# A change to a kernel

A Trainium2 kernel in Tile. Each change is traced through the code before it is run; then its result is given, and at the end why.

## The inputs

From the reference program:

~~~python
D_MODEL = 1024
BATCH = 1
SEQ = 512
DEPTH = 2
GRID_W = 64
CTX_LEN = 256
N_MIXERS = 3
N_RET = len(range(0, DEPTH, N_MIXERS))
N_HG = len(range(1, DEPTH, N_MIXERS))
N_M2 = len(range(2, DEPTH, N_MIXERS))
NORM_EPS = 1e-6
RET_HEADS = 4
RET_DK = D_MODEL // RET_HEADS
RET_DV = 2 * RET_DK
RET_PROJ = 2 * RET_HEADS * RET_DK + 2 * RET_HEADS * RET_DV
RET_CHUNK = 64
ROPE_BASE = 10000.0
HG_DK = 128
HG_HEADS = D_MODEL // HG_DK
HG_PROJ = 5 * D_MODEL
HG_CHUNK = 32
M2_DINNER = 2 * D_MODEL
M2_HEADDIM = 64
M2_HEADS = M2_DINNER // M2_HEADDIM
M2_GROUPS = 4
M2_HPG = M2_HEADS // M2_GROUPS
M2_DSTATE = 128
M2_CONV_DIM = M2_DINNER + 2 * M2_GROUPS * M2_DSTATE
M2_PROJ = M2_DINNER + M2_CONV_DIM + 2 * M2_HEADS
M2_CONV_W = 3
M2_CHUNK = 64
FFN_HIDDEN = 2816
FFN_CONV_W = 3
kernel_name = 'hybrid_ret_hgrn2_ssd_prefix_dit'
~~~

The reference program's inputs, by name, type and shape:

~~~text
x: float32 [1, 512, 1024]
c: float32 [1, 1024]
ctx: float32 [1, 256, 1024]
c_ctx: float32 [1024]
ada_w: float32 [2, 1024, 6144]
ada_b: float32 [2, 6144]
norm_g: float32 [2, 4, 1024]
ret_w_in: float32 [1, 1024, 6144]
ret_w_out: float32 [1, 2048, 1024]
ret_decay: float32 [1, 2, 4]
ret_gn: float32 [1, 2048]
hg_w_in: float32 [1, 1024, 5120]
hg_w_out: float32 [1, 1024, 1024]
hg_lb: float32 [2, 1024]
hg_gn: float32 [1, 1024]
m2_w_in: float32 [0, 1024, 5184]
m2_w_out: float32 [0, 2048, 1024]
m2_conv_w: float32 [0, 3, 3072]
m2_conv_b: float32 [0, 3072]
m2_dt_bias: float32 [0, 2, 32]
m2_a_log: float32 [0, 2, 32]
m2_d: float32 [0, 32]
m2_gn: float32 [0, 2048]
ffn_w_up: float32 [2, 1024, 5632]
ffn_conv_w: float32 [2, 3, 2816]
ffn_conv_b: float32 [2, 2816]
ffn_w_down: float32 [2, 2816, 1024]
~~~

## The kernel

This version passes the check below. Parts that the changes do not touch are left out, as marked.

~~~python
from collections import deque
from contextlib import ExitStack
import numpy as np
import concourse.bass as bass
import concourse.tile as tile
from concourse import mybir
F32 = mybir.dt.float32
F32R = mybir.dt.float32r
U8 = mybir.dt.uint8
AF = mybir.ActivationFunctionType
ALU = mybir.AluOpType
P = 128
D = 1024
NF = 8
TL = 512
TC = 256
T = TL + TC
W = 256
EPS = 1e-6
FT = 22
TINY = 1e-37
LAT = slice(0, TL)
CTX = slice(TL, T)
# ... lines 24 to 29 stand in the diff
        pool = lambda name, **kw: es.enter_context(tc.tile_pool(name=name, bufs=1, **kw))
        self.cp = pool("const")
        self.wp = pool("weights")
        self.up = pool("acts")
        self.dp = pool("scratch", space=bass.MemoryType.DRAM)
        self.pm = pool("psum", space=bass.MemoryType.PSUM)
    def acc(self, name, n=512):
        return self.pm.tile([P, 512], F32, tag="mm", name=name, bufs=6)[:, :n]
    def sml(self, name, n=512):
        return self.pm.tile([P, 512], F32, tag="sc", name=name, bufs=2)[:, :n]
    def const(self, name, dt=F32, pool=None, eng=None):
        ap = self.t[name]
        tl = (pool or self.cp).tile(list(ap.shape), dt, name="c_" + name)
        (eng or self.nc.scalar).dma_start(tl, ap)
        return tl
    def split(self, hi, lo, raw, eng=None):
        self.nc.scalar.activation(hi, raw, AF.Copy)
        (eng or self.nc.vector).tensor_tensor(lo, raw, hi.bitcast(F32), ALU.subtract)
    def wraw(self, srcs, kn, n, name):
        raw = self.wp.tile([P, kn, n], F32, tag="raw", name="r" + name, bufs=2)
        o = 0
        for s in srcs:
            self.nc.sync.dma_start(raw[:, :, o : o + s.shape[2]], s)
            o += s.shape[2]
        return raw
    def weights(self, srcs, kn, n, name, eng=None):
        raw = self.wraw(srcs if isinstance(srcs, list) else [srcs], kn, n, name)
        hi = self.wp.tile([P, kn, n], F32R, tag="hi", name="h" + name, bufs=2)
        lo = self.wp.tile([P, kn, n], F32R, tag="lo", name="l" + name, bufs=2)
        step = 1 if n == 512 else 2
        for k in range(0, kn, step):
            ks = slice(k, k + step)
            self.split(hi[:, ks], lo[:, ks], raw[:, ks], eng)
        return hi, lo
    def mm3g(self, outs, ks):
        nc = self.nc
        n = 3 * len(ks)
        for o, s in outs:
            i = 0
            for lh, ll, rh, rl in ks:
                for a, b in ((lh, rh), (lh, rl), (ll, rh)):
                    nc.tensor.matmul(o, a, b[:, s], start=(i == 0), stop=(i == n - 1))
                    i += 1
                yield 3 * o.shape[1]
    def mm3(self, outs, ks):
        for _ in self.mm3g(outs, ks):
            pass
# ... lines 77 to 85 stand in the diff
        return r
    def setup(self):
        nc, cp = self.nc, self.cp
        cT = self.const("cT", eng=nc.sync)
        self.fold, self.ada_b, self.norm_g, self.sel = (self.const(c) for c in ("fold", "ada_b", "norm_g", "sel"))
        self.rsel, self.ident = self.const("rsel"), self.const("ident")
        self.ones = cp.tile([P, P], F32, name="ones")
        nc.vector.memset(self.ones, 1.0)
        self.sc = cp.tile([P, NF, 32], F32, name="sc")
        nc.vector.memset(self.sc, 0.0)
        nc.scalar.activation(self.sc[:, :, 0:2], cT, AF.Silu)
        nc.vector.tensor_scalar(self.norm_g, self.norm_g, -0.5 / D, None, ALU.mult)
        self.mod = [cp.tile([P, 6, NF, 2], F32, name=f"mod{i}") for i in range(2)]
        self.rows = cp.tile([P, 2, 256], F32, name="rows")
        self.eps = cp.tile([P, 1], F32, name="eps")
        nc.vector.memset(self.eps, EPS)
        self.mv = {}
        self.gains = {k: self.dp.tile([2, D], F32, name=f"gain{k[0]}{k[1]}") for k in ((0, 2), (0, 5), (1, 2), (1, 5))}
        self.fill, self.acc_due, self.fin_due = deque(), None, None
    def small_params(self, tmp):
        nc, cp = self.nc, self.cp
        dec = self.const("ret_decay", eng=nc.sync)
        mk = lambda nm: cp.tile([P, 8], F32, name="lg_" + nm)
        x = tmp("lgs")
        nx, e, z, z2, s, w = (x[:, 8 * j : 8 * j + 8] for j in range(6))
        self.ret_lg, self.ret_nlg = mk("lg"), mk("nlg")
# ... lines 112 to 116 left out
        nc.vector.tensor_tensor(w, nx, w, ALU.subtract)
        nc.vector.scalar_tensor_tensor(e, w, 1.0, e, ALU.add, ALU.mult)
        nc.vector.tensor_scalar(w, e, 2.0, None, ALU.add)
# ... lines 120 to 134 left out
        mk = lambda nm: cp.tile([P, NF], F32, name="lb_" + nm)
# ... lines 136 to 147 left out
    def ada_mm(self, nm, raw, c):
        nc = self.nc
        rows = self.rows[:, c % 2]
        ps = self.sml("ada" + nm, 256)
# ... lines 152 to 164 left out
    def ada_now(self, i, s, c, big):
        nm = f"{i}_{s}_{c}"
        raw = big([P, NF, 256], F32, "rada" + nm)
# ... lines 168 to 170 left out
        rows = self.ada_mm(nm, raw, c)
# ... lines 172 to 178 left out
    def ada(self, i, s, spread=False):
        nc = self.nc
        scr = self.dp.tile([1 if spread else 4, 2, D], F32, name=f"ascr{i}_{s}")
        rows = self.rows
        load = lambda c: self.wraw([self.ada_src(i, s, c)], NF, 256, f"ada{i}_{s}_{c}")
        def part(c):
            rw = self.ada_mm(f"{i}_{s}_{c}", load(c), c)
            for v in range(2):
                nc.scalar.dma_start(scr[:, v, c * 256 : c * 256 + 256], rw[v:P:32, :])
# ... lines 188 to 235 left out
        ps = self.sml(f"adag{i}_{s}", P)[0:16]
# ... lines 237 to 246 left out
    def filler(self, n):
        for _ in range(n):
            if self.fill:
                self.fill.popleft()()
            elif self.acc_due:
                self.acc_due()
                self.acc_due = None
            elif self.fin_due:
                self.fin_due()
                self.fin_due = None
# ... lines 257 to 267 left out
        return self.up.tile(shape, dt, tag="u", name=name, bufs=4)
    def new_u(self, name):
        return [self.ubuf([P, 4, T], F32R, f"u{name}{j}") for j in range(4)]
    def uhl(self, u, k, s=ALL):
        return u[k // 4][:, k % 4, s], u[2 + k // 4][:, k % 4, s]
    def norm_in(self, nm, chunk, hsrc, mods, u, big, tmp, late):
        nc = self.nc
        t0, v = chunk
        cs = slice(t0, t0 + W)
        pair = lambda x, p: x[:, 2 * p : 2 * p + 2]
        hx = big([P, NF + 4, W], F32, "hc" + nm)
        yield "new"
        hc, sums = hx[:, :NF], hx[:, NF:]
        nc.sync.dma_start(hc, hsrc.rearrange("(f p) t -> p f t", p=P)[:, :, cs])
        yield "dma"
        for p in range(4):
            q = pair(sums, p // 2) if p % 2 == 0 else tmp(f"qh{p}{nm}").rearrange("p (a t) -> p a t", a=2)
            nc.scalar.activation(q, pair(hc, p), AF.Square)
            if p % 2:
                nc.vector.tensor_tensor(pair(sums, p // 2), pair(sums, p // 2), q, ALU.add)
        yield "sq_h"
        ps = self.sml(f"npsh{nm}", W)
        nc.vector.tensor_tensor(pair(sums, 0), pair(sums, 0), pair(sums, 1), ALU.add)
        self.colsum(ps, [sums[:, j] for j in range(2)])
        r = tmp(f"rh{nm}")
        rb = self.rstd(r[:, :W], r[:, W:], ps, D).unsqueeze(1).broadcast_to([P, 2, W])
        yield "norm_h"
        for p in range(4):
            (nc.gpsimd if p > 1 else nc.vector).tensor_tensor(pair(hc, p), pair(hc, p), rb, ALU.mult)
        yield "unit"
        A = mods()
        for p in range(4):
            uu = [pair(u[j + p // 2][:, :, cs], p % 2) for j in (0, 2)]
            for f in range(2):
                x, a = hc[:, 2 * p + f], A[:, 2 * p + f, v : v + 1]
                nc.scalar.activation(uu[0][:, f], x, AF.Copy, scale=a)
                nc.vector.scalar_tensor_tensor(uu[1][:, f], x, a, uu[0][:, f].bitcast(F32), ALU.mult, ALU.subtract)
            yield f"u{p}"
        for p in range(4):
            self.modulate(pair(hc, p), pair(A, p), pair(late(), p), v)
            self.split(*(pair(u[j + p // 2][:, :, cs], p % 2) for j in (0, 2)), pair(hc, p))
        yield "late"
    def handover(self, nm, y, hsrc, gain, mods, u, hdst, nb, big, tmp):
        nc = self.nc
        per = y[0].shape[1]
        hx = [big([P, 3, D], F32, f"hx{nm}{j}") for j in range((nb + 2) // 3)]
        if nb % 3:
            g = hx[-1][:, 2:3]
# ... lines 316 to 365 stand in the diff
            for x in g:
                if x == label:
                    break
    def modulate(self, x, A, B, v):
        for f in range(2):
            self.nc.gpsimd.tensor_scalar(x[:, f], x[:, f], A[:, f, v : v + 1], B[:, f, v : v + 1], ALU.mult, ALU.add)
    def evac(self, y, b, c, ps, first):
        per = y[0].shape[1]
        dst = y[b // per][:, b % per, c * 512 : c * 512 + 512]
        if first:
            self.nc.scalar.activation(dst, ps, AF.Copy)
# ... lines 377 to 442 stand in the diff
        wi = self.t["ret_w_in"].rearrange("(k p) n -> p k n", p=P)
        A = [self.ada_now(0, 1, c, big) for c in range(4)]
        B = [self.ada_now(0, 0, c, big) for c in range(4)]
        h = [self.norm_in(f"in{ci}", ch, self.t["hT"], lambda: self.modvec(0, "A1"), u, big, tmp,
                          lambda: self.mod[0][:, 0]) for ci, ch in enumerate(BOTH)]
        def go(*gs):
            for g in gs:
                next(g, None)
        ws = [None, None]
        def lw(z):
            raw = self.wraw([wi[:, :, 1024 * z : 1024 * z + 256]], NF, 256, f"rl{z}")
            hi = self.wp.tile([P, NF, 256], F32R, tag="hi", name=f"hrl{z}", bufs=2)
            lo = self.wp.tile([P, NF, 256], F32R, tag="lo", name=f"lrl{z}", bufs=2)
            ws[z] = (hi, lo)
            yield
            for k in range(0, NF, 2):
                ks = slice(k, k + 2)
                self.split(hi[:, ks], lo[:, ks], raw[:, ks], None if z == 0 and k > 2 else nc.gpsimd)
                yield
        w0, w1 = lw(0), lw(1)
        to, (h0, h1, h2) = self.to, h
        go(*A)
        for g in h:
            to(g, "new")
        go(*B)
        with self.tc.manual_schedule(engines={mybir.EngineType.Activation}):
            go(A[0], A[0], A[1])
            to(h0, "dma")
            go(A[1], A[0])
            to(h0, "sq_h")
            go(A[1])
            to(h0, "norm_h", "unit")
            go(A[2], A[2], A[3], w0, A[3], A[2])
# ... lines 476 to 488 left out
        bx = tmp("bx", 256).rearrange("p (k m) -> p k m", m=32)
        wb = [self.cp.tile([P, 2, 2], F32, name=f"wb{z}") for z in range(2)]
        def wbias(z):
            ps = self.sml(f"wb{z}", 256)
            for n, w in enumerate(ws[z]):
# ... lines 494 to 497 left out
            rows = self.rows[:, z]
            nc.scalar.activation(rows, ps, AF.Copy)
            yield
            pt = self.sml(f"wbt{z}", 4)
            for m in range(2):
                nc.tensor.matmul(pt[:, 2 * m : 2 * m + 2], rows[:, m * P : m * P + P], self.fold, start=True, stop=True)
# ... lines 504 to 506 left out
            yield
        wbs = [wbias(z) for z in range(2)]
        def split_b():
            nc.vector.memset(bx, 0.0)
            nc.vector.tensor_copy(bx[:, :, 0:2], bs)
        def each(ps):
            for j in range(4):
                epi(j, ps[j], wb[j // 2][:, j % 2])
        hooks = {
            (0, 1): lambda: to(h1, "norm_h", "unit"),
            (0, 2): lambda: (to(h1, "u3"), to(h2, "norm_h", "unit"), go(B[0])),
            (0, 3): lambda: (go(B[1], B[0]), extra()),
            (1, 0): lambda: (go(B[2], B[1]), to(h2, "u3")),
            (1, 1): lambda: go(B[3], B[2]),
            (1, 2): lambda: (go(B[3]), split_b(), to(h0, "late")),
            (1, 3): lambda: go(wbs[0]),
# ... lines 523 to 529 stand in the diff
        nc, t, tc = self.nc, self.t, self.tc
        wi = t["ret_w_in"].rearrange("(k p) n -> p k n", p=P)
        wo = t["ret_w_out"].rearrange("(k p) n -> p k n", p=P)
        es = ExitStack()
        rp = es.enter_context(tc.tile_pool(name="ret", bufs=1))
        big = lambda s, dt, n: rp.tile(s, dt, tag="b", name=n, bufs=7)
        tmp = lambda n, w=TL, dt=F32: rp.tile([P, TL], dt, tag="t", name=n, bufs=7)[:, :w]
        ogd = [self.dp.tile([P, 4, T], F32, name=f"ogd{h}") for h in range(3)]
        def strips(h):
            T1 = rp.tile([P, 896], F32, tag="T1", name=f"T1_{h}")
            T2 = rp.tile([P, 640], F32, tag="T2", name=f"T2_{h}")
            gf, ngb = self.ret_lg[:, h : h + 1], self.ret_nlg[:, 4 + h : 5 + h]
            def piece(dst, base, g, mask):
                w = dst.shape[1]
                nc.gpsimd.iota(dst, [[1, w]], base=base, channel_multiplier=-1, allow_small_or_imprecise_dtypes=True)
                nc.scalar.activation(dst, dst, AF.Exp, scale=g)
                if mask:
                    nc.gpsimd.affine_select(dst, dst, [[mask, w]], ALU.is_ge, 0.0, base=mask * base,
                                            channel_multiplier=-mask)
            for dst, n, bf, bb, m in ((T1, 448, -384, -384, 1), (T2, 320, 128, -640, 0)):
                for o in range(0, dst.shape[1], n):
                    s = slice(o, o + n)
                    tb = tmp(f"tb{h}{n}{o}", n)
                    piece(dst[:, s], o + bf, gf, m)
                    piece(tb, o + bb, ngb, -m)
                    nc.gpsimd.tensor_tensor(dst[:, s], dst[:, s], tb, ALU.add)
            return T1, T2
        def proj(col0, ncols, name, epi):
            for c in range(0, ncols, 256):
                wh, wl = self.weights(wi[:, :, col0 + c : col0 + c + 256], NF, 256, f"{name}{c}")
                for m in range(2):
                    pl, pc = self.acc(f"{name}l{c}{m}"), self.acc(f"{name}c{c}{m}", TC)
                    ms = slice(m * P, m * P + P)
                    self.mm3([(pl, LAT), (pc, CTX)],
# ... lines 564 to 567 left out
        def rot(X, h, which, j, pl, wb=None):
# ... lines 569 to 580 left out
        def flat(X, h, which, j, pc, wb=None):
# ... lines 582 to 590 left out
        def qk(h):
            X = [big([P, 2, 2, T], F32R, f"qk{which}_{h}") for which in range(2)]
# ... lines 593 to 595 left out
            for which in range(2):
                proj(which * 1024 + h * 256, 256, f"qk{which}_{h}_",
                     lambda j, pl, pc, which=which: epi(which, j, pl, pc))
            return X
        def vproj(h):
            vh, vl = big([P, 6, 512], F32R, f"vh{h}"), big([P, 6, 512], F32R, f"vl{h}")
            c0 = 2048 + h * 512
            ws = [self.weights(wi[:, 4 * c : 4 * c + 4, c0 : c0 + 512], 4, 512, f"v{h}_{c}", None if h or c else nc.gpsimd)
                  for c in range(2)]
            def mm(ps, s, c):
                ss = slice(s * P, s * P + P)
                for k in range(4):
                    uh, ul = self.uhl(u, 4 * c + k, ss)
                    wh, wl = ws[c][0][:, k], ws[c][1][:, k]
# ... lines 610 to 612 left out
            def tok(s, ps=None):
# ... lines 614 to 618 left out
                sm = rp.tile([P, 2], F32, tag="vs", name=f"vs{h}_{s}", bufs=2)
# ... lines 620 to 624 left out
            pss = [self.acc(f"v{h}_{s}") for s in range(2)] if h == 0 else [None] * 2
# ... lines 626 to 632 left out
        def attend(h, q, k, v, T1, T2):
# ... lines 634 to 673 left out
            def squares(ts, width):
                sq = [tmp(f"sq{h}{width}{d}", width) for d in range(4)]
# ... lines 676 to 688 left out
            def step(i):
# ... lines 690 to 696 left out
        def gate(h, on):
            og = [big([P, 4, T], F32R, f"og{j}_{h}") for j in range(2)] if h == 3 else None
            late = []
            def epi(m, pl, pc):
# ... lines 701 to 705 left out
                def rest():
                    for sg, s in sgs:
                        nc.vector.scalar_tensor_tensor(on[:, m, s], sg, self.ret_gn[:, h * 4 + m : h * 4 + m + 1],
                                                       on[:, m, s], ALU.mult, ALU.mult)
                    if og:
                        self.split(og[0][:, m], og[1][:, m], on[:, m])
# ... lines 712 to 722 left out
        with tc.manual_schedule(engines={mybir.EngineType.SP}):
# ... lines 724 to 729 left out
            def part(j, ps, wb):
                (rot if ps.shape[1] == TL else flat)(X0, 0, j // 2, j % 2, ps, wb)
# ... lines 732 to 735 left out
        st = strips(0)
        q, k = X0
        v = vproj(0)
        for h in range(4):
            on = attend(h, q, k, v, *st)
            if h < 3:
                st = strips(h + 1)
# ... lines 743 to 751 left out
        for h in range(3):
            alloc = self.ubuf if h < 2 else big
            ogs.append([alloc([P, 4, T], F32R, f"ogr{j}_{h}") for j in range(2)])
            for k in range(4):
                self.split(ogs[h][0][:, k], ogs[h][1][:, k], ogf[h][:, k])
        ogs.append(og)
        y = [big([P, 3, D], F32, f"yr{j}") for j in range(2)]
        for c in range(2):
            outs = [self.acc(f"wo{c}{b}") for b in range(6)]
            for h in range(3):
                wh, wl = self.weights(wo[:, 4 * h : 4 * h + 4, c * 512 : c * 512 + 512], 4, 512, f"wo{c}{h}")
                for b, ps in enumerate(outs):
                    for k in range(4):
                        xh, xl = (ogs[h][z][:, k, b * P : b * P + P] for z in range(2))
                        for z, (l, r) in enumerate(((xh, wh), (xh, wl), (xl, wh))):
                            nc.tensor.matmul(ps, l, r[:, k], start=(h == 0 and k == 0 and z == 0),
                                             stop=(h == 2 and k == 3 and z == 2))
                    if h == 2:
                        self.evac(y, b, c, ps, True)
                self.filler(1 + (h == 1))
        self.ada_end()
        w = [self.weights(wo[:, 12:16, c * 512 : c * 512 + 512], 4, 512, f"wot{c}") for c in range(2)]
        outs = self.tail(w, lambda k: (og[0][:, k], og[1][:, k]), y, 6, lambda nb: mk(nb, y, big, tmp), nxt)
        es.close()
# ... lines 776 to 784 stand in the diff
        wd = t["ffn_w_down"][i].rearrange("(k p) n -> p k n", p=P)
        both = nb == 6
        width = T if both else TL
        toks = [LAT, CTX] if both else [LAT]
        es = ExitStack()
        fp = es.enter_context(self.tc.tile_pool(name=f"ffn{i}", bufs=1))
        cw, cb = self.const("conv_w", pool=fp), self.const("conv_b", pool=fp)
        big = lambda s, dt, n: fp.tile(s, dt, tag="b", name=n, bufs=7)
        banks = lambda: [(self.acc(f"f{self.uid()}", s.stop - s.start), s) for s in toks]
        def conv(mt, pa):
            c = fp.tile([P, T], F32, tag="c", name=f"c{i}{mt}", bufs=4)
            w = lambda j: cw[:, i, j, mt : mt + 1]
            for ps, s in pa:
                nc.scalar.activation(c[:, s], ps, AF.Identity, bias=cb[:, i, mt : mt + 1], scale=w(1))
                L = 64 if s is LAT else TC
                c3 = c[:, s].rearrange("p (r l) -> p r l", l=L)
                p3 = ps.rearrange("p (r l) -> p r l", l=L)
                nc.vector.scalar_tensor_tensor(c3[:, :, 1:], p3[:, :, : L - 1], w(0), c3[:, :, 1:],
                                               ALU.mult, ALU.add)
                nc.vector.scalar_tensor_tensor(c3[:, :, : L - 1], p3[:, :, 1:], w(2), c3[:, :, : L - 1],
                                               ALU.mult, ALU.add)
            nc.scalar.activation(c[:, :width], c[:, :width], AF.Gelu_apprx_tanh)
            return c
        def gated(c, pv, hi, lo):
            for ps, s in pv:
                nc.vector.tensor_tensor(c[:, s], ps, c[:, s], ALU.mult)
            self.split(hi, lo, c[:, :width])
        tmp = lambda n: fp.tile([P, T], F32, tag="c", name=n, bufs=4)[:, :TL]
        sizes = (6, 6, 6, 4)
        gts, y = [], []
        def gview(k, part):
            gt = gts[part]
            if k >= 4 and len(gt) == 2:
                gt.append(big([P, 4, T], F32R, f"gt{i}{part}2"))
            v = lambda hl: (gt[hl][:, k] if k < 4 else gt[2][:, hl * 2 + k - 4])[:, :width]
            return v(0), v(1)
        def down(part):
# ... lines 822 to 824 left out
            for c in range(2):
                outs = [self.acc(f"f{self.uid()}") for _ in range(nb)]
                for k1 in range(0, nt, 3):
                    wh, wl = self.weights(wd[:, k0 + k1 : k0 + k1 + 3, c * 512 : c * 512 + 512], 3, 512,
                                          f"d{i}{part}{c}{k1}")
                    for b, ps in enumerate(outs):
                        for k in range(3):
                            xh, xl = (z[:, b * P : b * P + P] for z in gview(k1 + k, part))
                            for z, (l, r) in enumerate(((xh, wh), (xh, wl), (xl, wh))):
                                nc.tensor.matmul(ps, l, r[:, k], start=(k1 + k == 0 and z == 0),
                                                 stop=(k1 + k == nt - 1 and z == 2))
                        if k1 + 3 == nt:
                            self.evac(y, b, c, ps, part == 0)
                self.filler(1)
        unit = 0
        for part, nt in enumerate(sizes):
            gts.append([big([P, 4, T], F32R, f"gt{i}{part}{j}") for j in range(2)])
            for pr in range(nt // 2):
# ... lines 843 to 846 left out
                else:
                    wa = self.weights(wu[:, :, m0 * P : m0 * P + 256], NF, 256, f"ua{i}_{m0}")
                    wv = self.weights(wu[:, :, FT * P + m0 * P : FT * P + m0 * P + 256], NF, 256, f"uv{i}_{m0}")
                    for m in range(2):
                        ms = slice(m * P, m * P + P)
                        pa, pv = banks(), banks()
                        self.mm3(pa, [(wa[0][:, k, ms], wa[1][:, k, ms], *self.uhl(u, k)) for k in range(NF)])
                        c = conv(m0 + m, pa)
                        self.mm3(pv, [(wv[0][:, k, ms], wv[1][:, k, ms], *self.uhl(u, k)) for k in range(NF)])
                        gated(c, pv, *gview(2 * pr + m, part))
                        self.filler(1)
                unit += 1
                if part and pr == 0:
                    down(part - 1)
        if nxt is None:
            self.ada_end()
        w = [self.weights(wd[:, FT - 4 : FT, c * 512 : c * 512 + 512], 4, 512, f"dt{i}{c}") for c in range(2)]
        outs = self.tail(w, lambda k: gview(k, 3), y, nb, lambda nb: mk(nb, y, big, tmp), nxt)
# ... lines 865 to 875 stand in the diff
        wo = t["hg_w_out"].rearrange("(k p) n -> p k n", p=P)
        es = ExitStack()
        hp = es.enter_context(tc.tile_pool(name="hgrn", bufs=1))
        ies = ExitStack()
        ip = ies.enter_context(tc.tile_pool(name="heads", bufs=1))
        tl = lambda shape, tag, name, bufs: ip.tile(shape, F32, tag=tag, name=name, bufs=bufs)
        tmp = lambda n, w=TL: hp.tile([P, TL], F32, tag="t", name=n, bufs=8)[:, :w]
        mf = tl([P, 7, P], "L", "mf", 3)
        nc.scalar.dma_start(mf, t["masks"])
        masks = hp.tile([P, 7, P], U8, name="masks")
        nc.vector.tensor_copy(masks, mf)
        ident = self.ident
        half = lambda n: hp.tile([P, 4, TL], F32, tag="og", name=n, bufs=2)
        og = [half(f"hog{j}") for j in range(2)]
# ... lines 890 to 892 left out
        def vpart(h, ss):
            if not ss[0]:
                vs[h] = (self.weights(wi[:, :, 3072 + P * h : 3072 + P * h + 256], NF, 256, f"hv{h}"), [])
            (wh, wl), out = vs[h]
            for s in ss:
                ps = self.acc(f"hv{h}{s}", 256)
                yield from self.mm3g([(ps, ALL)], [(*self.uhl(u, k, slice(s * P, s * P + P)), wh[:, k], wl[:, k])
                                                   for k in range(NF)])
                out.append(tl([P, 256], "v", f"hv{h}{s}", 9))
                nc.scalar.activation(out[-1], ps, AF.Copy)
        def project(h, z, outs=None, between=()):
            AK = hp.tile([P, 2, 2, T], F32, tag="AK", name=f"AK{h}", bufs=2)
            A, K = AK[:, 0], AK[:, 1]
            oml, lb = self.oml[:, h : h + 1], self.lb[:, h : h + 1]
            z.update(A=A, K=K)
            done = 0
            for j, k in ((1, 2), (0, 4)):
# ... lines 910 to 916 stand in the diff
                    else:
                        ms = slice(m * P, m * P + P)
                        o = [(self.acc(f"hp{self.uid()}"), LAT)]
                        if j:
                            o.append((self.acc(f"hp{self.uid()}", TC), CTX))
                        yield from self.mm3g(o, [(wh[:, k_, ms], wl[:, k_, ms], *self.uhl(u, k_)) for k_ in range(NF)])
                    done += 1
                    if j:
                        for ps, s in o:
                            nc.scalar.activation(A[:, m, s], ps, AF.Sigmoid)
                            nc.scalar.activation(K[:, m, s], ps, AF.Sigmoid, scale=-1.0)
                        nc.gpsimd.tensor_scalar(A[:, m], A[:, m], oml, lb, ALU.mult, ALU.add)
                    else:
                        s, ps = tmp(f"qg{h}{m}"), o[0][0]
# ... lines 931 to 936 left out
        def attend(h, z):
            A, K, q, g = z["A"], z["K"], z["q"], z["g"]
            v = lambda n: vs[h - h % 2][1][n][:, (h % 2) * P : (h % 2) * P + P]
            k0 = tmp(f"k0{h}")
            nc.gpsimd.tensor_tensor(k0, K[:, 0, LAT], K[:, 1, LAT], ALU.add)
            Q = tl([P, 2, TL], "Q", f"Q{h}", 2)
            nc.vector.tensor_tensor(Q[:, 0], q, A[:, 0, LAT], ALU.mult)
            nc.gpsimd.tensor_tensor(Q[:, 1], q, A[:, 1, LAT], ALU.mult)
            tots, cur = [A], A
            for li in range(7):
                n = T >> (li + 1)
                nt = tl([P, 2, n], f"T{li}", f"T{li}_{h}", 1 if li < 6 else 2)
                pr = cur.rearrange("p d (n l) -> p d n l", l=2)
                nc.gpsimd.tensor_tensor(nt, pr[:, :, :, 0], pr[:, :, :, 1], ALU.mult)
# ... lines 951 to 954 left out
            for n in range(4):
                for b in range(2):
                    rows = slice(64 * b, 64 * b + 64)
# ... lines 958 to 960 left out
            for b in range(2):
                rows = slice(64 * b, 64 * b + 64)
                nc.vector.tensor_tensor(DG[rows, :, rows], n4(ps)[rows, :, rows],
                                        ident[rows, rows].unsqueeze(1).broadcast_to([64, 4, 64]), ALU.mult)
            for li in range(7):
# ... lines 966 to 974 left out
                for X, d, hd in ((K, 0, 0), (K, 1, 1), (Q, 0, 1), (Q, 1, 0)):
                    nb = X.shape[2] // (2 * hh)
# ... lines 977 to 981 left out
                for n in range(4):
                    for b in range(2):
                        rows, cols = (slice(64 * z, 64 * z + 64) for z in (b, b ^ x))
                        nc.tensor.matmul(ck(ps, n)[rows, cols], ck(L[:, 0], n)[:, rows], ck(L[:, 1], n)[:, cols],
                                         start=True, stop=True, tile_position=(0, 64 * b))
                for b in range(2):
                    rows, cols = (slice(64 * z, 64 * z + 64) for z in (b, b ^ x))
# ... lines 989 to 992 left out
            order = ((4, 5, 0, 1, 2, 3), (5, 4, 3, 2, 1, 0))
# ... lines 994 to 1002 left out
            for d in range(2):
                st = tl([P, P], "s0", f"s0{h}{d}", 2)
# ... lines 1005 to 1067 left out
        for _ in chain(project(0, z, outs0), vpart(0, range(3))):
# ... lines 1069 to 1086 left out
        outs = self.tail(w, lambda k: (gh[1][:, k], gh[3][:, k]), y, 4, lambda nb: mk(nb, y, big, tmp), nxt, 1)
        es.close()
        return outs
    def run(self):
        with self.tc.manual_schedule(engines={mybir.EngineType.PE}):
            self.body()
# ... lines 1093 to 1101 left out
            def mk(nb, y, big, tmp):
                mods = lambda: (self.modvec(nxt[0], nxt[1]), self.mod[nxt[0]][:, nxt[2]])
                return self.handover(nm, y, hsrc, gain, mods, None if nxt is None else u(), hdst, nb, big, tmp)
# ... lines 1105 to 1110 left out
        outs = self.retention(u0, mk1, (lambda: self.ffn_lead(0), u1))
# ... lines 1112 to 1114 left out
        outs = self.ffn(0, outs, u1(), 6, mk2, (self.hgrn_lead, u2))
        self.ada(1, 5)
        outs = self.hgrn(outs, u2(), mk3, (lambda: self.ffn_lead(1), u3))
# ... lines 1118 to 1123 left out
        cs = np.stack([np.cos(ang.astype(np.float64)), np.sin(ang.astype(np.float64)) * sgn], 1)
# ... lines 1125 to 1181 left out
~~~

## The check

Each version is built for the chip and then run in the instruction-level simulator with its race detector on. The run must end, and the outputs must be finite and agree with the reference within bounds. A version can fail by a data race, a semaphore race, a deadlock, NaN or inf, wrong values, a read of memory that it has not written, or a refusal by the build. The simulator fills memory that was never written with NaN and refuses most reads of bytes that still belong to an earlier tile. Tile gives a tile its slot at its first write; tiles of one tag take their slots in the order in which the code first writes them, while other ready work may be reordered; a deadlock over slots is found when the kernel is built.

## Change 1, to the kernel above

~~~diff
--- before.py
+++ after.py
@@ -24,6 +24,35 @@
 ALL = slice(None)
 BOTH = [(0, 0), (256, 0), (512, 1)]
 LATENT = BOTH[:2]
+class Step:
+    def __init__(self, eng, cost, deps, rank, emit, slack):
+        self.eng, self.cost, self.deps, self.rank, self.emit, self.slack = eng, cost, deps, rank, emit, slack
+        self.end = None
+class Plan:
+    def __init__(self):
+        self.steps = []
+    def add(self, eng, cost, deps, rank, emit, slack=0.0):
+        self.steps.append(Step(eng, cost, list(deps), rank, emit, slack))
+        return self.steps[-1]
+    def run(self):
+        free = {"PE": 0.0, "ACT": 0.0, "DVE": 0.0}
+        left = list(self.steps)
+        now = 0.0
+        while left:
+            ready = lambda s: max([d.end + 0.1 + s.slack for d in s.deps], default=0.0)
+            known = [s for s in left if all(d.end is not None for d in s.deps)]
+            for eng in free:
+                can = [s for s in known if s.eng == eng and ready(s) <= now and free[eng] <= now]
+                if can:
+                    s = min(can, key=lambda s: s.rank)
+                    s.emit()
+                    s.end = free[eng] = now + s.cost
+                    left.remove(s)
+                    known.remove(s)
+            known = [s for s in left if all(d.end is not None for d in s.deps)]
+            nxt = [max(ready(s), free[s.eng]) for s in known]
+            if left:
+                now = max(now, min(nxt))
 class Net:
     def __init__(self, es, tc, t):
         self.tc, self.nc, self.t = tc, tc.nc, t
@@ -77,9 +106,13 @@
     def colsum(self, out, parts):
         for j, a in enumerate(parts):
             self.nc.tensor.matmul(out, self.ones, a, start=(j == 0), stop=(j == len(parts) - 1))
+    def newton(self, r, ssum):
+        self.refine(r[:, 0:1], r[:, 1:2], ssum, D)
     def rstd(self, r, w, ssum, n):
+        self.nc.scalar.activation(r, ssum, AF.Abs_reciprocal_sqrt, bias=self.eps, scale=1.0 / n)
+        return self.refine(r, w, ssum, n)
+    def refine(self, r, w, ssum, n):
         nc = self.nc
-        nc.scalar.activation(r, ssum, AF.Abs_reciprocal_sqrt, bias=self.eps, scale=1.0 / n)
         nc.vector.tensor_tensor(w, r, r, ALU.mult)
         nc.vector.scalar_tensor_tensor(w, ssum, n * EPS, w, ALU.add, ALU.mult)
         nc.vector.scalar_tensor_tensor(r, w, -3.0 * n, r, ALU.add, ALU.mult)
@@ -316,50 +349,89 @@
         else:
             g = big([P, 3, D], F32, "gr" + nm)[:, 0:2]
         small = lambda n, w: self.cp.tile([P, w], F32, tag=f"sm{w}", name=f"{n}{nm}", bufs=6)
-        def load():
-            rows = hsrc.rearrange("(b p) d -> p b d", p=P)
-            for j, x in enumerate(hx):
-                n = min(3, nb - 3 * j)
-                nc.sync.dma_start(x[:, :n], rows[:, 3 * j : 3 * j + n])
-            for v in range(g.shape[1]):
-                nc.scalar.dma_start(g[:, v], self.gains[gain][v : v + 1].broadcast_to([P, D]))
-        def block(b):
-            ts, v = slice(b * P, b * P + P), int(b >= 4)
-            yb, hb = y[b // per][:, b % per], hx[b // 3][:, b % 3]
-            ss = small(f"ss{b}", 4)
-            r = small(f"r{b}", 2)
+        rows = hsrc.rearrange("(b p) d -> p b d", p=P)
+        for j, x in enumerate(hx):
+            n = min(3, nb - 3 * j)
+            nc.sync.dma_start(x[:, :n], rows[:, 3 * j : 3 * j + n])
+        for v in range(g.shape[1]):
+            nc.scalar.dma_start(g[:, v], self.gains[gain][v : v + 1].broadcast_to([P, D]))
+        yb = lambda b: y[b // per][:, b % per]
+        hb = lambda b: hx[b // 3][:, b % 3]
+        if u is not None:
+            A, B = mods()
+        def norms(b, tails):
+            ts, v, pr = slice(b * P, b * P + P), int(b >= 4), b // 2
+            ss, r, q, dg = {}, {}, {}, {}
+            add = self.plan.add
+            half = lambda c: slice(c * 512, c * 512 + 512)
+            def evac(c):
+                if not c:
+                    ss[0] = small(f"ss{b}", 4)
+                nc.vector.tensor_tensor(yb(b)[:, half(c)], tails[c].ps, yb(b)[:, half(c)], ALU.add)
+            def square(c):
+                nc.scalar.activation(tmp(f"sq{nm}{b}{c}"), yb(b)[:, half(c)], AF.Square, accum_out=ss[0][:, c : c + 1])
+            def start(d, x):
+                d[0] = small(f"{'rq'[d is q]}{b}", 2)
+                nc.scalar.activation(d[0][:, 0:1], x, AF.Abs_reciprocal_sqrt, bias=self.eps, scale=1.0 / D)
+            sq = []
             for c in range(2):
-                cs = slice(c * 512, c * 512 + 512)
-                ps = yield
-                nc.vector.tensor_tensor(yb[:, cs], ps, yb[:, cs], ALU.add)
-                nc.scalar.activation(tmp(f"sq{nm}{b}{c}"), yb[:, cs], AF.Square, accum_out=ss[:, c : c + 1])
-            nc.vector.tensor_tensor(ss[:, 2:3], ss[:, 0:1], ss[:, 1:2], ALU.add)
-            ry = self.rstd(r[:, 0:1], r[:, 1:2], ss[:, 2:3], D)
-            nc.vector.scalar_tensor_tensor(yb, yb, ry, g[:, v], ALU.mult, ALU.mult)
-            nc.vector.tensor_tensor(hb, hb, yb, ALU.add)
+                e = add("DVE", 0.67, [tails[c]], (pr, 0), lambda c=c: evac(c))
+                tails[c].freed = e
+                sq.append(add("ACT", 0.75, [e], (pr, 1), lambda c=c: square(c)))
+            n = add("DVE", 0.16, sq, (-1,), lambda: nc.vector.tensor_tensor(ss[0][:, 2:3], ss[0][:, 0:1], ss[0][:, 1:2],
+                                                                            ALU.add))
+            n = add("ACT", 0.28, [n], (-1,), lambda: start(r, ss[0][:, 2:3]))
+            n = add("DVE", 0.55, [n], (-1,), lambda: self.newton(r[0], ss[0][:, 2:3]))
             if u is None:
-                nc.sync.dma_start(hdst[ts], hb)
-                yield "end"
-                return
-            nc.gpsimd.dma_start(hdst[ts], hb)
-            nc.scalar.activation(yb, hb, AF.Square, accum_out=ss[:, 3:4])
-            r2 = small(f"q{b}", 2)
-            rh = self.rstd(r2[:, 0:1], r2[:, 1:2], ss[:, 3:4], D)
-            nc.scalar.activation(yb, hb, AF.Copy, scale=rh)
-            yield "z"
-            A, B = mods()
-            z = yb.rearrange("p (f c) -> p f c", c=P)
-            for j in range(2):
-                ps = self.sml(f"tr{nm}{b}{j}")
-                for f in range(4):
-                    nc.tensor.transpose(ps[:, f * P : f * P + P], z[:, 4 * j + f], self.ident)
-                for f in range(4):
-                    k = 4 * j + f
-                    nc.scalar.activation(z[:, k], ps[:, f * P : f * P + P], AF.Identity,
-                                         scale=A[:, k, v : v + 1], bias=B[:, k, v : v + 1])
-                self.split(u[j][:, :, ts], u[2 + j][:, :, ts], z[:, 4 * j : 4 * j + 4])
-            yield "u"
-        return load, [block(b) for b in range(nb)]
+                for c in range(2):
+                    cs = half(c)
+                    n = add("DVE", 1.35, [n], (pr, 2), lambda cs=cs: (
+                        nc.vector.scalar_tensor_tensor(yb(b)[:, cs], yb(b)[:, cs], r[0][:, 0:1], g[:, v, cs],
+                                                       ALU.mult, ALU.mult),
+                        nc.vector.tensor_tensor(hb(b)[:, cs], hb(b)[:, cs], yb(b)[:, cs], ALU.add),
+                        (nc.sync, nc.scalar)[c].dma_start(hdst[ts, cs], hb(b)[:, cs])))
+                return None
+            n = add("DVE", 1.28, [n], (pr, 2), lambda: nc.vector.scalar_tensor_tensor(
+                yb(b), yb(b), r[0][:, 0:1], g[:, v], ALU.mult, ALU.mult))
+            n = add("DVE", 1.23, [n], (pr, 2), lambda: (
+                nc.vector.tensor_tensor(hb(b), hb(b), yb(b), ALU.add), nc.gpsimd.dma_start(hdst[ts], hb(b))))
+            n = add("ACT", 1.23, [n], (pr, 3), lambda: nc.scalar.activation(yb(b), hb(b), AF.Square,
+                                                                           accum_out=ss[0][:, 3:4]))
+            n = add("ACT", 0.28, [n], (-1,), lambda: start(q, ss[0][:, 3:4]))
+            n = add("DVE", 0.55, [n], (-1,), lambda: self.newton(q[0], ss[0][:, 3:4]))
+            def diag():
+                dg[0] = self.cp.tile([P, P], F32, tag="diag", name=f"dg{nm}{b}", bufs=4)
+                nc.vector.tensor_scalar(dg[0], self.ident, q[0][:, 0:1], None, ALU.mult)
+            n = add("DVE", 0.25, [n], (-1,), diag)
+            return n, dg
+        def turn(pr, ready):
+            add, v, cs = self.plan.add, int(pr == 2), slice(pr * W, pr * W + W)
+            done = []
+            for j in range(4):
+                ps = {}
+                def cross(j=j, ps=ps):
+                    ps[0] = self.sml(f"tr{nm}{pr}{j}").rearrange("p (f t) -> p f t", f=2)
+                    for f in range(2):
+                        for z, (_, dg) in enumerate(ready):
+                            k = 2 * j + f
+                            nc.tensor.matmul(ps[0][:, f, z * P : z * P + P], hb(2 * pr + z)[:, k * P : k * P + P], dg[0],
+                                             start=True, stop=True)
+                x = yb(2 * pr + j // 2).rearrange("p (f t) -> p f t", f=4)[:, j % 2 * 2 : j % 2 * 2 + 2]
+                hi, lo = (u[z + j // 2][:, j % 2 * 2 : j % 2 * 2 + 2, cs] for z in (0, 2))
+                def mod(j=j, ps=ps, x=x):
+                    for f in range(2):
+                        k = 2 * j + f
+                        nc.scalar.activation(x[:, f], ps[0][:, f], AF.Identity, scale=A[:, k, v : v + 1],
+                                             bias=B[:, k, v : v + 1])
+                prev = self.cross[-2:][:1] if len(self.cross) > 1 else []
+                t = add("PE", 0.45, [n for n, _ in ready] + prev, (0,), cross, 1.0)
+                m = add("ACT", 0.95, [t], (pr, 4), mod)
+                self.cross.append(m)
+                e = add("ACT", 0.62, [m], (pr, 5), lambda hi=hi, x=x: nc.scalar.activation(hi, x, AF.Copy))
+                done.append(add("DVE", 0.67, [e], (pr, 6), lambda hi=hi, lo=lo, x=x: nc.vector.tensor_tensor(
+                    lo, x, hi.bitcast(F32), ALU.subtract)))
+            return done
+        return norms, turn
     @staticmethod
     def to(g, *labels):
         for label in labels:
@@ -377,66 +449,100 @@
         else:
             self.nc.vector.tensor_tensor(dst, ps, dst, ALU.add)
     def tail(self, w, x, y, nb, mk, nxt, mid=None):
-        load, gens = mk(nb)
-        load()
-        for g in gens:
-            next(g)
-        def part(b, c, kr, ps):
+        self.plan, self.cross = Plan(), []
+        add = self.plan.add
+        norms, turn = mk(nb)
+        def part(step, b, c, kr):
+            if step.ps is None:
+                step.ps = self.acc(f"tl{self.uid()}")
             for k in kr:
                 xh, xl = (z[:, b * P : b * P + P] for z in x(k))
                 for z, (l, r) in enumerate(((xh, w[c][0]), (xh, w[c][1]), (xl, w[c][0]))):
-                    self.nc.tensor.matmul(ps, l, r[:, k], start=(k == 0 and z == 0), stop=(k == 3 and z == 2))
-            if kr[-1] == 3:
-                gens[b].send(ps)
+                    self.nc.tensor.matmul(step.ps, l, r[:, k], start=(k == 0 and z == 0), stop=(k == 3 and z == 2))
         order = [(b, c) for b in range(nb - 2) for c in range(2)] + [(nb - 2 + b, c) for c in range(2) for b in range(2)]
         n0 = 2 if mid is None else 4
-        pss = [self.acc(f"tl{self.uid()}") for _ in range(n0)]
-        for e, ps in zip(order, pss):
-            part(*e, range(3), ps)
+        parts = []
+        def begin(st, b, c, kr):
+            st.emit = lambda: part(st, b, c, kr)
+        for n, (b, c) in enumerate(order):
+            st = add("PE", 2.73 if n >= n0 else 2.05, [], (1, n + (n >= n0) * 20), None)
+            st.ps = None
+            begin(st, b, c, range(4) if n >= n0 else range(3))
+            parts.append(st)
         if mid is not None:
-            self.filler(mid)
-        for e, ps in zip(order, pss):
-            part(*e, range(3, 4), ps)
-        done = 0
-        for n, (b, c) in enumerate(order[n0:], n0):
-            part(b, c, range(4), self.acc(f"tl{self.uid()}"))
-            if nxt and n >= 6 and n % 2 == 0 and done < nb - 3:
-                next(gens[done])
-                done += 1
-        if not nxt:
-            return None
-        load, ctx = nxt[0]()
-        ws = [z() for z in load]
-        turn = lambda b: lambda: next(gens[b])
-        if nb == 6:
-            hooks = {(0, 0): turn(3), (0, 2): turn(4), (1, 0): turn(5)}
-        else:
-            turn(1)()
-            hooks = {(0, 0): turn(2), (0, 1): turn(3)}
-        return self.lead(ws, ctx, nxt[1](), BOTH if nb == 6 else LATENT, hooks)
+            add("PE", 0.5, [], (1, 18), lambda: self.filler(mid))
+        last = list(parts)
+        for n, (b, c) in enumerate(order[:n0]):
+            st = add("PE", 0.68, [parts[n]], (1, 19, n), None)
+            def rest(n=n, b=b, c=c):
+                part(parts[n], b, c, range(3, 4))
+                last[n].ps = parts[n].ps
+            st.emit = rest
+            last[n] = st
+        by = {e: last[n] for n, e in enumerate(order)}
+        ready = [norms(b, [by[b, c] for c in range(2)]) for b in range(nb)]
+        for n in range(6, len(order)):
+            parts[n].deps.append(last[n - 6].freed)
+        outs = None
+        if nxt:
+            outs = self.lead(*nxt[0](), nxt[1](), BOTH if nb == 6 else LATENT,
+                             [turn(p, ready[2 * p : 2 * p + 2]) for p in range(nb // 2)],
+                             [by[nb - 1, c] for c in range(2)], [p.freed for p in last[-6:]])
+        with self.tc.manual_schedule(engines={mybir.EngineType.Activation, mybir.EngineType.DVE}):
+            self.plan.run()
+        return outs and outs()
     def uid(self):
         self.n_uid = getattr(self, "n_uid", 0) + 1
         return self.n_uid
-    def lead(self, ws, ctx, u, chunks, hooks):
-        pl = [self.acc(f"ld{self.uid()}") for _ in range(4)]
-        pc = [None] * 4
-        self.lead_ps = pl, pc
-        for z in range(2):
-            if ctx[z]:
-                bank = self.acc(f"ld{self.uid()}")
-                pc[2 * z], pc[2 * z + 1] = bank[:, :TC], bank[:, TC : 2 * TC]
+    def lead(self, specs, ctx, u, chunks, us, freed, banks):
+        add, nc = self.plan.add, self.nc
+        wt, need, pl, pc = [], [], [], [None] * 4
+        for z, (srcs, name) in enumerate(specs):
+            raw = self.wraw(srcs, NF, 256, name)
+            hl = []
+            wt.append(hl)
+            need.append([])
+            for k in range(0, NF, 2):
+                ks = slice(k, k + 2)
+                def hi(ks=ks, raw=raw, hl=hl, name=name):
+                    if not hl:
+                        hl.extend(self.wp.tile([P, NF, 256], F32R, tag=t, name=t[0] + name, bufs=2) for t in ("hi", "lo"))
+                    nc.scalar.activation(hl[0][:, ks], raw[:, ks], AF.Copy)
+                e = add("ACT", 0.6, [freed[z]], (-1 if z == 0 else 1, 9), hi)
+                need[z].append(add("DVE", 0.67, [e], (-1 if z == 0 else 1, 9), lambda ks=ks, raw=raw, hl=hl: (
+                    nc.vector.tensor_tensor(hl[1][:, ks], raw[:, ks], hl[0][:, ks].bitcast(F32), ALU.subtract))))
+        def piece(ci, t0, v, j):
+            if not pl:
+                pl.extend(self.acc(f"ld{self.uid()}") for _ in range(4))
+                for z in range(2):
+                    if ctx[z]:
+                        bank = self.acc(f"ld{self.uid()}")
+                        pc[2 * z], pc[2 * z + 1] = bank[:, :TC], bank[:, TC : 2 * TC]
+            wh, wl = wt[j // 2]
+            ms = slice(j % 2 * P, j % 2 * P + P)
+            self.mm3([(pc[j] if v else pl[j][:, t0 : t0 + W], slice(t0, t0 + W))],
+                     [(wh[:, k, ms], wl[:, k, ms], *self.uhl(u, k)) for k in range(NF)])
         for ci, (t0, v) in enumerate(chunks):
             for j in range(4):
-                if v and pc[j] is None:
-                    continue
+                if not v or ctx[j // 2]:
+                    add("PE", 2.88, us[ci] + need[j // 2] + banks[:4], (2, ci, j), lambda ci=ci, t0=t0, v=v, j=j:
+                        piece(ci, t0, v, j), 0.2)
+        return lambda: [[(pl[j], LAT)] + ([(pc[j], CTX)] if pc[j] is not None else []) for j in range(4)]
+    def lead_in(self, ws, u, hooks):
+        pl = [self.acc(f"ld{self.uid()}") for _ in range(4)]
+        pc = []
+        for z in range(2):
+            bank = self.acc(f"ld{self.uid()}")
+            pc += [bank[:, :TC], bank[:, TC : 2 * TC]]
+        self.lead_ps = pl, pc
+        for ci, (t0, v) in enumerate(BOTH):
+            for j in range(4):
                 wh, wl = ws[j // 2]
                 ms = slice(j % 2 * P, j % 2 * P + P)
                 o = pc[j] if v else pl[j][:, t0 : t0 + W]
-                cs = slice(t0, t0 + W)
-                self.mm3([(o, cs)], [(wh[:, k, ms], wl[:, k, ms], *self.uhl(u, k)) for k in range(NF)])
+                self.mm3([(o, slice(t0, t0 + W))], [(wh[:, k, ms], wl[:, k, ms], *self.uhl(u, k)) for k in range(NF)])
                 if (ci, j) in hooks:
                     hooks[ci, j]()
-        return [[(pl[j], LAT)] + ([(pc[j], CTX)] if pc[j] is not None else []) for j in range(4)]
     def first(self, u, big, tmp, extra, epi):
         nc = self.nc
         pair = lambda x, p: x[:, 2 * p : 2 * p + 2]
@@ -523,7 +629,7 @@
             (2, 0): lambda: (go(wbs[1], wbs[0]), to(h1, "late")),
             (2, 1): lambda: (go(wbs[1]), each(self.lead_ps[0])),
         }
-        self.lead(ws, (True, True), u, BOTH, hooks)
+        self.lead_in(ws, u, hooks)
         each(self.lead_ps[1])
         to(h2, "late")
     def retention(self, u, mk, nxt):
@@ -776,9 +882,7 @@
         return outs
     def ffn_lead(self, i):
         wu = self.t["ffn_w_up"][i].rearrange("(k p) n -> p k n", p=P)
-        def load(c):
-            return self.weights(wu[:, :, c : c + 256], NF, 256, f"fl{i}{c}", None if c else self.nc.gpsimd)
-        return [lambda: load(0), lambda: load(FT * P)], (i == 0, i == 0)
+        return [([wu[:, :, c : c + 256]], f"fl{i}{c}") for c in (0, FT * P)], (i == 0, i == 0)
     def ffn(self, i, outs0, u, nb, mk, nxt):
         nc, t = self.nc, self.t
         wu = t["ffn_w_up"][i].rearrange("(k p) n -> p k n", p=P)
@@ -865,11 +969,10 @@
         es.close()
         return outs
     def hgrn_lead(self):
-        return [lambda: self.hgrn_w(0, 1, 2, self.nc.gpsimd), lambda: self.hgrn_w(0, 0, 4)], (True, False)
-    def hgrn_w(self, h, j, k, eng=None):
+        return [(self.hgrn_src(0, *jk), f"hl{jk[0]}") for jk in ((1, 2), (0, 4))], (True, False)
+    def hgrn_src(self, h, *cols):
         wi = self.t["hg_w_in"].rearrange("(k p) n -> p k n", p=P)
-        col = lambda j: wi[:, :, 1024 * j + P * h : 1024 * j + P * h + P]
-        return self.weights([col(j), col(k)], NF, 256, f"hw{h}{j}{k}", eng)
+        return [wi[:, :, 1024 * j + P * h : 1024 * j + P * h + P] for j in cols]
     def hgrn(self, outs0, u, mk, nxt):
         nc, t, tc = self.nc, self.t, self.tc
         wi = t["hg_w_in"].rearrange("(k p) n -> p k n", p=P)
@@ -910,7 +1013,7 @@
                 if not j:
                     yield from between
                 if not outs:
-                    wh, wl = self.hgrn_w(h, j, k)
+                    wh, wl = self.weights(self.hgrn_src(h, j, k), NF, 256, f"hw{h}{j}{k}")
                 for m in range(2):
                     if outs:
                         o = outs[done]
~~~

### Trace

1. The diff in order.
 - `Step`, `Plan`: Python list scheduler; emission order on PE, ACT, DVE comes from simulated times.
 - `newton`/`refine`: the rsqrt seed and its refinement are separated.
 - `handover`: per-block steps; tags `sm4` and `sm2` (6 slots), new tag `diag` (4), `sml` banks tag "sc" (2); transpose replaced by matmul with a scaled identity.
 - `tail`: PE steps, "mm" banks (6), the `filler(mid)` step, lead steps added before emission; ACT and DVE are placed in manual order.
 - `lead`: raw loads ("raw", 2 slots) at planning time, "hi"/"lo" (2 each) when the step is emitted.
 - `lead_in`: the old lead for `first`.
 - `ffn_lead`, `hgrn_lead`, `hgrn_src`: return sources rather than loaded weights.

2. Plan mechanics. Ranks are integer tuples, so `min` compares them. Each step needs `d.end` of all its deps, and `emit` runs after these are set. `last[n-6].freed` is read after `norms` has set `tails[c].freed = e` on every entry of `last`, because `by` maps exactly those steps. For the first n0 steps, `rest` copies `parts[n].ps` into `last[n].ps` before the DVE `evac` reads `tails[c].ps`. These attributes exist before they are used.

3. PSUM "mm". With nb=6 there are 12 parts; part 6 depends on the evacuation of part 0 and part 11 on that of part 5. Lead pieces depend on `banks[:4]`, the evacuations of the last six parts' first four. The context banks make at most 4+2=6; context pieces come through `us[2]`, whose blocks 4 and 5 include all remaining evacuations. With nb=4 there are no context banks. Two 256-column groups in one bank run one after the other, each completed by `mm3`; by the Trainium skill's PSUM page `first_mm` clears bits and not data, so the finished half stays.

4. Turn arithmetic. `cross` computes hb[:,k*128:+128].T @ dg, the transposed block with each token column scaled by its rstd: shape [128,128], both operands F32 in SBUF, output one quarter of a 512-column bank. For j=0 the columns are k=0,1; for j=3, k=6,7, matching `u[z + j//2]`, rows j%2*2 onward. The scratch `x` lies in yb(2pr+j//2), whose last reader was the residual add, with the later Square output also ordered earlier. No value goes astray.

5. Small tiles. Could `sm2` or `diag` run dry? Per block r and q make 12 of `sm2` over six blocks, each used shortly after its rank -1 step, with blocks about 5.5 apart on PE. Diag 4 reuses diag 0 after pair 0's four crosses, which have rank (0,) and precede the remaining parts once ready. "sc" reuse in turns is covered by `self.cross[-2:][:1]`, the modulate step two back. No cycle shows from these.

6. Raw slots. In `tail`, `outs = self.lead(*nxt[0](), ...)` runs before `self.plan.run()`. `lead` executes `raw = self.wraw(srcs, NF, 256, name)` twice at once, with `self.nc.sync.dma_start` as the first write. So both "raw" slots go to lead raw 0 and lead raw 1, after the tail weights' raws are split. Their readers, `hi` on ACT and the subtract on DVE, are emitted only in the plan, with dependency `freed[z]`, the PE steps (nb-1, 0) and (nb-1, 1).

7. What do those readers need at run time? `hi` allocates `self.wp.tile(..., tag=t, ..., bufs=2)` for "hi" and "lo". Both slots of each tag hold `w[0]` and `w[1]`, the tail weights, which the tail's matmuls read. w[0] is released after order entry (nb-1,0), which for nb=4 is entry 5 of 0..7. Thus lead raw 0 is released only after PE has run entry 5.

8. The hgrn tail is the one with `mid`: `self.tail(w, ..., nxt, 1)`, n0=4. PE ranks: parts 0..3 at (1,0)..(1,3); `add("PE", 0.5, [], (1, 18), lambda: self.filler(mid))`; rests at (1,19,n); parts 4..7 at (1,24)..(1,27). Hence the filler is emitted after four partial sums and before any rest or entry 5. PE is manually ordered by `run`, so its instructions execute in that order.

9. What does the filler emit? `self.fill.popleft()()` if the queue is not empty. The printed `part(c)` of `ada` is `rw = self.ada_mm(..., load(c), c)`, and `load` is `self.wraw([...], NF, 256, ...)`: another "raw" tile, allocated when popped. `ada_mm` takes `self.sml` and multiplies by that raw tile. The call `self.ada(1, 5)` directly precedes `self.hgrn`. Lines 188 to 235, which fill the queue, and the hgrn head loop are left out, so whether a part remains at this point is not printed; the argument `mid`=1 indicates that work is expected there.

10. The chain with a part in the queue: the ada matmul on PE waits for its raw DMA; that DMA is the third raw first write after the two lead raws and waits for lead raw 0's release; the release waits for `hi` on ACT and the subtract on DVE; these wait for a "hi" slot, held by w[0]; w[0] is held by rests and parts 4, 5 on PE; these stand behind the ada matmul. The cycle closes. In the old code the filler ran before `load, ctx = nxt[0]()`, so its raw came ahead of the lead raws and no such edge existed. If the queue instead supplied `acc_due` or `fin_due`, no raw tile would be taken by what is printed.

11. Remaining places. `mods()` is now called when the handover is built; retention runs `ada_end` before its tail, and ada(1,5) only feeds a gain. `nxt` None gives no turn, and `ready` goes unused. The final DMAs write disjoint column halves of `hdst`. `lead_in` repeats the old context allocation with both banks always present, as `first` passed (True, True) before.

12. Weighing. Arithmetic, bank reuse and ordering of the rewritten handover close. The raw slot cycle in the hgrn tail is met when the kernel is built and does not depend on timing, given a queued ada part; only the hidden queue content keeps it from certainty. The forecast is a slot deadlock found by the build.

Verdict before the run: it deadlocks (chance of passing: 36 in 100).

### Result

The version deadlocked.

~~~text
DeadlockException: Deadlock detected!
Tile rada1_5_2_15416 (needed by I-15417, InstDMACopy from kernel.py::81) is waiting for a slot of tag 'raw' of pool 'weights' (bufs=2); all of that tag's slots are held by rfl10_15370, rfl12816_15372.
If the tiles on a line above must be live at the same time, raise bufs= for their tag or give some of them another tag.
  line 1281, in kernel: with tile.TileContext(nc, schedule_with_timeline_sim=True) as tc:
~~~

## Trying a fix

Steps 6 to 10 found this fault. The message confirms the queued part: `rada1_5_2`, popped by `filler(mid)`, waits for tag 'raw' (bufs=2), held by `rfl10` and `rfl12816`, the two lead raws. A repair must put the filler's raw load before theirs in the `mid` tail; elsewhere the early loads can stay.

~~~diff
--- before.py
+++ after.py
@@ -450,5 +450,5 @@
             self.nc.vector.tensor_tensor(dst, ps, dst, ALU.add)
     def tail(self, w, x, y, nb, mk, nxt, mid=None):
-        self.plan, self.cross = Plan(), []
+        self.plan, self.cross, self.fetch = Plan(), [], []
         add = self.plan.add
         norms, turn = mk(nb)
@@ -471,5 +471,5 @@
             parts.append(st)
         if mid is not None:
-            add("PE", 0.5, [], (1, 18), lambda: self.filler(mid))
+            add("PE", 0.5, [], (1, 18), lambda: (self.filler(mid), [f() for f in self.fetch]))
         last = list(parts)
         for n, (b, c) in enumerate(order[:n0]):
@@ -489,4 +489,7 @@
                              [turn(p, ready[2 * p : 2 * p + 2]) for p in range(nb // 2)],
                              [by[nb - 1, c] for c in range(2)], [p.freed for p in last[-6:]])
+        if mid is None:
+            for f in self.fetch:
+                f()
         with self.tc.manual_schedule(engines={mybir.EngineType.Activation, mybir.EngineType.DVE}):
             self.plan.run()
@@ -499,5 +502,6 @@
         wt, need, pl, pc = [], [], [], [None] * 4
         for z, (srcs, name) in enumerate(specs):
-            raw = self.wraw(srcs, NF, 256, name)
+            raw = []
+            self.fetch.append(lambda raw=raw, srcs=srcs, name=name: raw.append(self.wraw(srcs, NF, 256, name)))
             hl = []
             wt.append(hl)
@@ -508,8 +512,8 @@
                     if not hl:
                         hl.extend(self.wp.tile([P, NF, 256], F32R, tag=t, name=t[0] + name, bufs=2) for t in ("hi", "lo"))
-                    nc.scalar.activation(hl[0][:, ks], raw[:, ks], AF.Copy)
+                    nc.scalar.activation(hl[0][:, ks], raw[0][:, ks], AF.Copy)
                 e = add("ACT", 0.6, [freed[z]], (-1 if z == 0 else 1, 9), hi)
                 need[z].append(add("DVE", 0.67, [e], (-1 if z == 0 else 1, 9), lambda ks=ks, raw=raw, hl=hl: (
-                    nc.vector.tensor_tensor(hl[1][:, ks], raw[:, ks], hl[0][:, ks].bitcast(F32), ALU.subtract))))
+                    nc.vector.tensor_tensor(hl[1][:, ks], raw[0][:, ks], hl[0][:, ks].bitcast(F32), ALU.subtract))))
         def piece(ci, t0, v, j):
             if not pl:
~~~

The ada raw is now written before both lead raws, and its matmul waits only for the four partial sums. The second lead raw then waits for that matmul. The `hi` steps depend on entries 5 and 7, ranked behind the filler, so `raw[0]` exists when they are emitted. Slot counts stay the same. The risk is a fault hidden behind the deadlock, such as in the left-out lines of `ada_mm` under manual ACT order, or in values never yet simulated. Chance of passing: 82 in 100.

The patched version passed the check.

The pass confirms that loading the ada raw before the lead raws cures the deadlock. The forecast's "its matmul waits only for the four partial sums" is false: it needs its own raw DMA too, by left-out lines of `ada_mm`. The try's "must" is too strong: the message also names raising `bufs=` or giving a tile another tag, and neither was tried. In the `mid` tail the patch gives up planning-time lead loads. The `hi` steps name no dependency on the fetch; only PE ranks place it first. The patched version was not run on a chip.

## Why change 1 failed

A tile's first write needs a slot of its tag, and first writes of one tag keep code order. When earlier tiles hold every slot, at least one of them must therefore be releasable without the later tile. Here the two lead raws held both slots, and by the printed code their readers waited for tail matmuls that stood behind the ada matmul in the manual PE order. Before the change, `tail` called `self.filler(mid)` ahead of `load, ctx = nxt[0]()`, so the filler's raw was written first.

On a chip. The build stops while the instructions are being ordered, so no program exists and nothing reaches a chip.

The trace in hindsight. Step 10 decided it, on the early `wraw` of step 6 and the PE ranks of step 8. Step 9 rested on left-out lines for the content of the queue; the message settles that doubt, since an ada part was popped. The message does not print the chain through "hi" and PE, so that part stays an inference from the code. Step 5 found no `sm2` or `diag` cycle, and the patched version, with those steps unchanged, passed. The deciding steps 6, 8 and 10 hold.

To carry over. When a change moves a tile's first write ahead of other first writes of its tag, as from emission time to planning time, check whether each tile now written later, also by a queued callback, still finds a free slot or at least one holder that can be released without it.
